# A change to a kernel

A Trainium2 kernel in raw Bass. Each change is traced through the code before it is run; then its result is given, and at the end why.

## The inputs

From the reference program:

~~~python
D_MODEL = 2048
BATCH = 1
SEQ = 256
DEPTH = 1
N_BRANCHES = 3
POOL_WINDOWS = (2, 4, 8, 16)
N_POOL_GROUPS = 4
POOL_DIM = D_MODEL // 2
POOL_GROUP_DIM = POOL_DIM // N_POOL_GROUPS
CONV_DIM = D_MODEL // 2
CONV_WIDTH = 3
N_HEADS = 8
HEAD_DIM = 128
N_KV_HEADS = 2
GROUP = N_HEADS // N_KV_HEADS
ATTN_DIM = N_HEADS * HEAD_DIM
IDX_HEADS = 16
IDX_DIM = 64
TOPK_MAX = 256
Q_BLOCK = 128
NUM_BUCKETS = 32
MAX_EXACT = NUM_BUCKETS // 2
MAX_DISTANCE = 128
BRANCH_DIM = D_MODEL // 2
MLP_HIDDEN = 4 * D_MODEL
NORM_EPS = 1e-6
IN_SPLITS = (POOL_DIM, CONV_DIM, CONV_DIM, CONV_DIM, ATTN_DIM, N_KV_HEADS * HEAD_DIM,
             N_KV_HEADS * HEAD_DIM, IDX_HEADS * IDX_DIM, IDX_DIM, IDX_HEADS)
IN_WIDTH = sum(IN_SPLITS)
CTX_LEN = 256
GRID_W = 64
ATT_W = (3 * D_MODEL) // 4
N_Q_HEADS = ATT_W // HEAD_DIM
N_KV_HEADS_2 = 4
Q_PER_KV = N_Q_HEADS // N_KV_HEADS_2
KV_W = N_KV_HEADS_2 * HEAD_DIM
FNET_W = D_MODEL // 4
N_FNET_GROUPS = 4
FNET_GROUP = FNET_W // N_FNET_GROUPS
def setup_inputs(seed=0):
    out = dict(first_inputs(seed))
    for name, value in second_inputs(seed + 1).items():
        if name != "x":
            out[name + "_2"] = value
    return out
def setup_inputs(seed=0):
    import zlib
    import numpy as np
    out = dict(_drawn_inputs(seed))
    spreads = {}
    factors = {'ctx_2': 5.758,
     'b_ada_2': 8.0,
     'norm_g_2': 8.0,
     'q_norm_g_2': 8.0,
     'k_norm_g_2': 8.0,
     'final_g_2': 5.563}
    for name, (base, spread) in spreads.items():
        noise = np.random.default_rng([zlib.crc32(name.encode()), seed]).standard_normal(out[name].shape)
        drawn = base * np.exp(spread * noise) if base else spread * noise
        out[name] = __import__('jax').numpy.asarray(drawn.astype(out[name].dtype))
    for name, factor in factors.items():
        out[name] = (out[name] * factor).astype(out[name].dtype)
    return out
~~~

## The kernel

This version passes the check below. Parts that the changes do not touch are left out, as marked.

~~~python
import math
from collections import defaultdict
from contextlib import ExitStack
import numpy as np
import concourse.bass as bass
from concourse import mybir
from concourse.alu_op_type import AluOpType as ALU
ACT = mybir.ActivationFunctionType
AX = mybir.AxisListType.X
F32 = mybir.dt.float32
F32R = mybir.dt.float32r
D = 2048
EPS = 1e-6
KC = 2
# ... lines 15 to 20 stand in the diff
TURN_QK = ((6, 7), (5, 7), (5, 7), (5, 7), (5, 4))
def constants():
    t = np.arange(256)
    onehot = np.zeros((32, 384), np.float32)
    for j in range(384):
        d = 255 - j
        if d >= 0:
            b = d if d < 16 else min(16 + int(math.log(d / 16) / math.log(8) * 16), 31)
            onehot[b, j] = 1.0
    cm = np.where(t[None, :] <= t[:, None], 0.0, -BIG)
    cm = cm.reshape(2, 128, 256).transpose(1, 0, 2).reshape(128, 512)
    inv = np.float32(10000.0) ** (-np.arange(32, dtype=np.float32) / np.float32(32))
    ang = np.stack([(t // 64).astype(np.float32)[:, None] * inv, (t % 64).astype(np.float32)[:, None] * inv], 1)
    co, si = np.cos(ang.astype(np.float64)), np.sin(ang.astype(np.float64))
    rc = np.tile(np.stack([co, co], 2).reshape(256, 128), (1, 4))
    rs = np.tile(np.stack([-si, si], 2).reshape(256, 128), (1, 4))
    rc = rc.reshape(2, 128, 512).transpose(1, 0, 2).reshape(128, 1024)
    rs = rs.reshape(2, 128, 512).transpose(1, 0, 2).reshape(128, 1024)
# ... lines 39 to 105 left out
def program(nc, a, out, scratch_e, scratch_x):
    ctx = ExitStack()
    with ctx:
# ... lines 109 to 120 left out
        ends = {j.end - 1: j for j in jobs}
# ... lines 122 to 136 left out
        pe_at, act_at, dve_at = defaultdict(list), defaultdict(list), defaultdict(list)
        def side(table, q, part, *arg):
            table[q].append((part, arg))
        side(pe_at, 6, "vectors_b")
        side(dve_at, 7, "vectors_b", 0)
        side(act_at, 10, "vectors_b")
        side(dve_at, 11, "vectors_b", 1)
        for tt in range(2):
            side(act_at, 8 + tt, "x0_square", tt)
            side(dve_at, 8 + tt, "x0_var", tt)
        side(dve_at, 10, "x0_diagonal")
        side(pe_at, 11, "x0_spread")
        side(dve_at, 11, "x0_spread")
        for p, q in enumerate((12, 15, 18, 20, 22, 25, 27, 29)):
            side(dve_at, q, "x0_norm", p)
            side(act_at, q + 1, "x0_high", p)
            side(dve_at, q + 2, "x0_low", p)
        for u in range(2, 8):
            side(pe_at, u - 1, "turn_x", u)
        for u in range(3, 8):
            side(act_at, u - 2, "turn_x", u)
            side(dve_at, u - 2, "turn_x", u)
        side(pe_at, 7, "bias_row")
        side(dve_at, 8, "bias_row")
        units = [(1, par, i) for i in range(4) for par in range(2)] + [(0, par, i) for i in range(2) for par in range(2)]
        for u in range(12):
            q = of["vw"].end + 1 + 4 * (u // 2)
            if u % 2 == 0:
                side(pe_at, q, "index_dots", u)
            side(act_at, q + 1, "index_relu", u)
            side(dve_at, q + 1 + 2 * (u % 2), "index_sum", u)
        for tt in range(2):
            for r in range(4):
                side(dve_at, of["vw"].end + 25 + 4 * tt + r, "top_rounds", tt, r)
        for g in range(4):
            q = of["vw"].end + 11 + 4 * g
            side(dve_at, q, "pool_window", g)
            side(pe_at, q + 2, "pool_weight", g)
            side(act_at, q + 3, "pool_scale", g)
            side(dve_at, q + 3, "pool_low", g)
        for b in range(2):
            for c in range(4):
                side(dve_at, of[f"cc{b}"].end + 1 + c, "conv_taps", b, c)
        for i in range(4):
            q = of["q1"].end + 2 + 10 * i
            for h in (2 * i, 2 * i + 1):
                side(pe_at, q, "scores1", h)
                side(dve_at, q + 1, "softmax1_max", h)
                side(act_at, q + 1, "softmax1_exp", h)
# ... lines 186 to 194 stand in the diff
                side(dve_at, ada_at[8 * j + 7] - 2 + f, "ada_quarters", j, f)
        side(pe_at, ada_at[63] + 2, "ada_fold")
        side(dve_at, ada_at[63] + 3, "ada_columns")
        for tt in range(2):
            side(dve_at, of["wo3"].end + tt, "x1_add", tt)
        for tt in range(2):
            q = of["wo1"].first + 7 + tt
            side(dve_at if tt else act_at, q, "ctx_norm", tt)
            q = of["wo3"].end + 1 + tt
            side(act_at, q, "x1_square", tt)
            side(dve_at, q, "row_var", 2, tt)
            side(dve_at, q + 1, "row_norm", 2, tt)
            q = of["dn33"].end + 1 + tt
            side(dve_at, q, "mlp_add", tt)
            q = of["dn33"].end + 2 + tt
            side(act_at, q, "x2_square", tt)
            side(dve_at, q, "row_var", 3, tt)
            side(dve_at, q + 1, "row_norm", 3, tt)
        for i in range(4):
            side(act_at, of["wo1"].first + 1 + i, "ctx_square", i)
        side(pe_at, of["wo1"].first + 5, "ctx_sums")
        side(dve_at, of["wo1"].first + 5, "ctx_var")
        for i in range(8):
            q = of["wo1"].first + 9 + i * 11 // 7
            side(dve_at, q, "ctx_turn", i)
            side(act_at, q + 1, "turn_x", 8 + i)
            side(dve_at, q + 2, "turn_x", 8 + i)
        for s, q0, n in ((2, of["kc"].first + 6, 2), (3, of["vc"].first + 7, 2)):
            for i in range(8):
                side(pe_at, q0 + i // 4 * (4 // n), "turn_x", 8 * s + i)
                side(act_at, q0 + i // n, "turn_x", 8 * s + i)
                side(dve_at, q0 + i // n, "turn_x", 8 * s + i)
        for s, name in enumerate(("kc", "k", "qq0", "qq1", "qq2")):
            q = of[name].end
            for tt in range(2):
                later = tt + (s >= 3)
                side(act_at, q + later, "scale_qk", s, tt)
                if s:
                    side(dve_at, q + later, "rotate", s, tt)
                side(pe_at, q + (7 if s == 3 else 5), "turn_qk", s, tt)
                side(act_at, q + (7 if s == 3 else 5), "turn_qk", s, tt)
                if s:
                    side(dve_at, q + (7 if s == 3 else 5), "turn_qk", s, tt)
        side(act_at, of["k"].end + 8, "split_kc")
        side(dve_at, of["k"].end + 9, "split_kc")
# ... lines 240 to 258 stand in the diff
            side(act_at, q + 1, "fourier_t", g)
            if g:
                side(act_at, q + 1, "fourier_d", g - 1)
            side(pe_at, q + 3, "fourier_d", g)
            dve_at[q + 4].insert(0, ("fourier_d", (g,)))
            if g == 3:
                side(act_at, q + 4, "fourier_d", g)
        top = [(nc.sbuf_base + 63) // 64 * 64]
        def at(name, shape, off, dt=F32):
            return nc.alloc_sbuf_tensor_at(name, shape, dt, offset=off)
        def sb(name, shape, dt=F32):
            size = 4 * int(np.prod(shape[1:]))
            t = at(name, shape, top[0], dt)
            top[0] += (size + 31) // 32 * 32
            return t
        raw = [sb(f"raw{i}", [128, KC, 512]) for i in range(NRAW)]
        def line(shift):
            top[0] += (shift - top[0]) % 256
# ... lines 277 to 291 left out
        tmp = [sb(f"tmp{i}", [128, 512]) for i in range(6)]
# ... lines 293 to 313 left out
        v1 = bg("v1", [128, 2, 256], 11)
# ... lines 315 to 329 left out
        yah, yal = bg("yah", [128, 8, 256], 52, F32R), bg("yal", [128, 8, 256], 60, F32R)
# ... lines 331 to 356 left out
        keyed = [at(f"keyed{e}", [128, 4, 256], tmp_at + 4096 * e) for e in range(2)]
# ... lines 358 to 365 left out
        hi_of = {"xr": op1h, "x0": op0h, "x1": op0h, "x2": op0h, "pool": op1h, "conv": op1h, "mix": op1h, "hid0": op1h, "hid1": op1h, "hid2": op1h,
                 "hid3": op1h, "att": op1h, "four": op1h, "ya": yah, "ctx": hch, "mg": mgh}
        lo_of = {"xr": op1l, "x0": op0l, "x1": op0l, "x2": op0l, "pool": op1l, "conv": op1l, "mix": op1l, "hid0": op1l, "hid1": op1l, "hid2": op1l,
                 "hid3": op1l, "att": op1l, "four": op1l, "ya": yal, "ctx": hcl, "mg": mgl}
        def x0t(k, n):
            return x0t_parts[0][:, k:k + n, :] if k < 12 else x0t_parts[1][:, k - 12:k - 12 + n, :]
        columns = {}
        used = [0]
        def col(name, n=2):
            if name not in columns:
                columns[name] = used[0]
                used[0] += n
                assert used[0] <= 420
            return stat[:, columns[name]:columns[name] + n]
        bank = [ctx.enter_context(nc.psum_tensor(f"ps{i}", [128, 512], F32)) for i in range(8)]
        def pair_of(job):
            return bank[2 * job.pair], bank[2 * job.pair + 1]
        def turned_x0(u, j):
# ... lines 384 to 389 stand in the diff
            return ctx.enter_context(nc.semaphore("s_" + name))
        s_raw = [sem(f"raw{i}") for i in range(NRAW)]
        s_hi, s_lo, s_pe = sem("chunk_high"), sem("chunk_low"), sem("chunk_done")
        s_pair = [sem("pair0_read"), sem("pair1_read")]
        s_ada, s_adam, s_adav, s_a5 = sem("ada_block"), [sem("gate_summed0"), sem("gate_summed1")], sem("gate_added"), sem("gate_bias")
        s_adaq, s_adaf = sem("ada_quarters"), sem("ada_folded")
        s_acol = sem("ada_columns")
        s_dve = sem("dve_step")
        s_const = sem("pool_constants")
        s_x = [sem(f"x_columns{i}") for i in range(2)]
        s_raw0a = sem("raw0_first_row")
        s_va, s_vg, s_vb, s_ident = sem("vectors_a"), sem("gate_vectors"), sem("vectors_b"), sem("ident")
        s_vst, s_vat, s_vsu, s_vbt, s_csig, s_csil = sem("va_turned"), sem("vat"), sem("vb_turned"), sem("vbt"), sem("c_sigmoid"), sem("c_silu")
        s_cm, s_gqk, s_oneh, s_relb, s_pm, s_pw = sem("cm"), sem("gqk"), sem("oneh"), sem("rel_bias"), sem("recip"), sem("pw")
        s_sumsq, s_var, s_rstd, s_rows = sem("row_squares"), sem("variance"), sem("rstd"), sem("rows_normed")
        s_o2first = sem("o2_first_rows")
        s_zero, s_turn0, s_x0s, s_x0h0, s_x0hi, s_oper0, s_lo0 = (
            sem("zeros"), sem("x0_turned"), sem("x0_gained"), sem("x0_high_first"), sem("x0_high"), sem("x_operand_first"), sem("chunk_low_first"))
# ... lines 408 to 412 left out
        s_v1 = sem("v1")
        s_winr, s_pwm, s_psc, s_phi, s_plo = sem("pool_window"), sem("pool_weight"), sem("pool_scaled"), sem("pool_high"), sem("pool_operand")
        s_cy, s_chi, s_clo = sem("conv_taps"), sem("conv_high"), sem("conv_operand")
        s_sc1, s_max1, s_exp1, s_p1, s_tr1, s_trr1, s_av1, s_yhi, s_ya = (
            sem("scores1"), sem("max1"), sem("exp1"), sem("prob1"), sem("prob1_turned"), sem("prob1_read"), sem("values1"), sem("ya_high"), sem("ya_operand"))
# ... lines 418 to 428 left out
        s_sc2, s_scr2, s_max2, s_peak2, s_less2, s_exp2, s_sum2, s_total2, s_share2, s_av2, s_atv, s_ahi, s_att = (
            sem("scores2"), sem("scores2_read"), sem("max2"), sem("max2_all"), sem("scores2_less"), sem("exp2"), sem("sum2"), sem("sum2_all"),
            sem("share2"), sem("values2"), sem("att_gated"), sem("att_high"), sem("att_operand"))
# ... lines 432 to 506 left out
        def _(pool):
# ... lines 508 to 546 left out
            pool.wait_ge(s_ya, 8)
# ... lines 548 to 599 left out
            pool.wait_ge(s_av2, 12)
# ... lines 601 to 620 left out
        def _(pe):
            def turn_x0_part(kt, ps):
                for tt in range(2):
                    mm = pe.transpose(ps[:, 128 * tt:128 * tt + 128], x0[:, tt, 128 * kt:128 * kt + 128], ident[:, :])
# ... lines 625 to 632 left out
            def turn_x(u):
# ... lines 634 to 638 left out
                ps = bank[4 + u % 4]
# ... lines 640 to 647 left out
                for i in range(4):
                    kt, tt = 2 * kp + i // 2, i % 2
                    mm = pe.transpose(ps[:, 128 * i:128 * i + 128], src[:, tt, 128 * kt:128 * kt + 128], ident[:, :])
# ... lines 651 to 666 left out
            def ctx_sums():
                pe.wait_ge(s_sumsq, 6)
                pe.wait_ge(s_ya, 8)
# ... lines 670 to 688 left out
                        if j == nh - 1:
                            mm.then_inc(s_idx, 1)
            def pool_weight(g):
                if g == 0:
                    pe.wait_ge(s_pw, 16)
                pe.wait_ge(s_winr, g + 1)
                if g:
                    pe.wait_ge(s_psc, 2 * g)
                for dt in range(2):
                    for ct in range(2):
                        mm = pe.matmul(bank[7][:, 256 * dt:256 * dt + 256], pw[:, g, ct, 128 * dt:128 * dt + 128],
                                       tmp[4][:, 256 * ct:256 * ct + 256], start=ct == 0, stop=ct == 1)
                mm.then_inc(s_pwm, 1)
            def scores1(h):
                ps = bank[4 + h % 2]
                if h == 0:
                    pe.wait_ge(s_pair[of["q0"].pair], of["q0"].after)
# ... lines 706 to 712 stand in the diff
                ps, p = bank[4 + h % 2], tmp[2 + 2 * (h % 2)]
                pe.wait_ge(s_p1, h + 1)
                for i in range(3):
# ... lines 716 to 726 stand in the diff
                pe.wait_ge(s_rot, 2 * s + tt + 1)
                if s == 0:
                    pe.wait_ge(s_turned, 15 + tt)
                elif s == 1:
                    pe.wait_ge(s_turned, 22 + 2 * tt)
                elif s == 2:
                    pe.wait_ge(s_qkl, 1 + tt)
                elif s == 3:
                    pe.wait_ge(s_scr2, 4)
                elif s == 4:
                    pe.wait_ge(s_scr2, 8)
                    pe.wait_ge(s_atv, 8)
                for h in range(4):
                    mm = pe.transpose(ps[:, 128 * h:128 * h + 128], t1[:, 128 * h:128 * h + 128], ident[:, :])
                mm.then_inc(s_qkt, 1)
            def scores2(h):
                e, kv = h % 2, h // 3
                if h in (0, 4, 8):
                    pe.wait_ge(s_qkl, 4 + h // 2)
                if h == 0:
                    pe.wait_ge(s_kcl, 1)
                    pe.wait_ge(s_turned, 24)
# ... lines 749 to 760 stand in the diff
                    mm = pe.matmul(ps, kl[:, kv, keys], qh, start=False, stop=True)
                mm.then_inc(s_sc2, 1)
            def values2(h):
                e, kv = h % 2, h // 3
                if h == 0:
                    pe.wait_ge(s_pair[of["vx"].pair], of["vx"].after)
                pe.wait_ge(s_exp2, h + 1)
                for st in range(4):
                    vv = vx if st < 2 else vc
                    mm = pe.matmul(bank[4][:, 256 * e:256 * e + 256], vv[:, st % 2, 128 * kv:128 * kv + 128], keyed[e][:, st, :],
                                   start=st == 0, stop=st == 3)
                mm.then_inc(s_av2, 1)
            def fourier_t(g):
                if g == 0:
                    pe.wait_ge(s_fft, 32)
                    pe.wait_ge(s_pair[of["ub"].pair], of["ub"].after)
                    pe.wait_ge(s_scr2, 8)
# ... lines 778 to 790 left out
            parts = {"turn_x": turn_x, "x0_spread": x0_spread, "vectors_b": vectors_b, "bias_row": bias_row, "ctx_sums": ctx_sums, "ada_fold": ada_fold, "index_dots": index_dots, "pool_weight": pool_weight,
                     "scores1": scores1, "turn1": turn1, "values1": values1, "turn_x": turn_x,
                     "turn_qk": turn_qk, "scores2": scores2, "values2": values2, "fourier_t": fourier_t, "fourier_d": fourier_d}
            def operand_wait(job, k):
# ... lines 795 to 802 left out
                elif job.x == "ya":
                    pe.wait_ge(s_ya, k + 2)
# ... lines 805 to 814 left out
            def chunk(q, tts=(0, 1), half=None):
# ... lines 816 to 827 left out
                for kk in range(KC):
# ... lines 829 to 832 left out
                    if job.mode == "T":
                        parts_of = [(banks[tt][:, 0:job.n], tt, 0, job.n) for tt in tts]
                        if job.name == "o23" and 1 in tts:
                            halves = [(banks[1][:, 0:256], 1, 0, 256), (bank[4][:, 0:256], 1, 256, 512)]
                            parts_of[-1:] = halves if half is None else halves[half:half + 1]
                        for o, tt, c0, c1 in parts_of:
                            rows = slice(tt, 256, 2) if job.name == "ub" else slice(128 * tt, 128 * tt + 128)
# ... lines 840 to 850 left out
                if half == 0:
# ... lines 852 to 869 left out
            assert not any(pe_at[q] for q in range(NQ - NSPL, NQ))
            for q in range(NQ - NSPL):
                for name, arg in pe_at[q]:
# ... lines 873 to 876 left out
            for half in range(2):
                for q in range(NQ - NSPL, NQ):
                    chunk(q, (1,), half)
        @block.scalar
        def _(act):
            act.dma_start(vst[0:64, :], a["norm_gains"].rearrange("l g (r c) -> (l g r) c", c=128)).then_inc(s_va, 16)
            def high_first(kk):
                act.wait_ge((s_raw0a, s_raw[0])[kk], 16)
                act.activation(whi["W"][0][:, kk, :], raw[0][:, kk, :], ACT.Copy).then_inc((s_hi0, s_hi)[kk], 1)
# ... lines 886 to 890 left out
            def x0_high(p):
                act.wait_ge(s_xn, p + 1)
                act.activation(op0h[:, 2 * p:2 * p + 2, :], x0t(2 * p, 2), ACT.Copy).then_inc(s_xnhi, 1)
            def high(q):
# ... lines 895 to 899 left out
                act.activation(whi[job.mode][q % NSPL][:, :, 0:job.n], raw[i][:, :, 0:job.n], ACT.Copy).then_inc(s_hi, 1)
            def square(src, junk, name, tt):
                act.activation(junk, src[:, tt, :], ACT.Square, accum_out=norm_col(name, tt)[0]).then_inc(s_sumsq, 1)
            def ctx_norm(tt):
                act.wait_ge(s_rstd, norm_no["ctx", 0])
                for b in range(4 * tt, 4 * tt + 4):
                    x = ctxs[:, :, b, :]
                    op = act.activation(x, x, ACT.Copy, scale=norm_col("ctx", 0)[1][:, b:b + 1])
# ... lines 908 to 930 left out
            def turn_x(u):
# ... lines 932 to 935 left out
                ps, tm = bank[4 + u % 4], tmp[2 + u % 2]
                if s == 1:
                    ps = ctxt[:, 2 * kp:2 * kp + 2, :].rearrange("p k t -> p (k t)")
# ... lines 939 to 945 left out
                for j in range(2):
# ... lines 947 to 949 left out
                    i = act.activation(tm[:, 256 * j:256 * j + 256], ps[:, 256 * j:256 * j + 256], ACT.Identity, bias=bias, scale=scale)
# ... lines 951 to 959 left out
            def pool_scale(g):
                act.wait_ge(s_pwm, g + 1)
                if g:
                    act.wait_ge(s_plo, g)
                for dt in range(2):
                    c = 2 * g + dt
                    act.activation(tmp[5][:, 256 * dt:256 * dt + 256], bank[7][:, 256 * dt:256 * dt + 256], ACT.Copy,
                                   scale=vbt[:, c:c + 1]).then_inc(s_psc, 1)
                act.wait_ge(s_psc, 2 * g + 2)
                act.activation(op1h[:, 2 * g:2 * g + 2, :], half(tmp[5]), ACT.Copy).then_inc(s_phi, 1)
            def softmax1_exp(h):
                p, st = tmp[2 + 2 * (h % 2)], col(f"a1_{h}", 8)
                act.wait_ge(s_max1, h + 1)
                for tt in range(2):
                    L = p[:, 0:128] if tt == 0 else p[:, 128:384]
                    act.activation(L, L, ACT.Exp, bias=st[:, 2 + tt:3 + tt], accum_out=st[:, 4 + tt:5 + tt]).then_inc(s_exp1, 1)
            def turn1(h):
# ... lines 977 to 984 stand in the diff
                act.wait_ge(s_rstd, norm_no[QK[s], tt])
                act.wait_ge(s_pair[job.pair], job.before + tt + 1)
                for h in range(4):
                    x = t1[:, 128 * h:128 * h + 128]
                    i = act.activation(x, x, ACT.Copy, scale=rs[:, h:h + 1])
                i.then_inc(s_rot if s == 0 else s_qks, 1)
            def turn_qk(s, tt):
                ps = bank[TURN_QK[s][tt]]
                dst = (ktc, ktx, qt, qt, qt)[s]
                h0 = (0, 0, 0, 4, 8)[s]
                act.wait_ge(s_qkt, 2 * s + tt + 1)
                act.activation(dst[:, h0:h0 + 4, 128 * tt:128 * tt + 128], ps[:, :].rearrange("p (h t) -> p h t", h=4), ACT.Copy).then_inc(s_qkr, 1)
            def split_kc():
                act.wait_ge(s_qkr, 4)
                act.activation(ktch, ktc[:, :, :], ACT.Copy).then_inc(s_kch, 1)
            def scores2(h):
                e = h % 2
                if h >= 2:
# ... lines 1003 to 1009 stand in the diff
                act.wait_ge(s_less2, h + 1)
                act.activation(p[:, :, :], p[:, :, :], ACT.Exp, scale=ATT_SCALE).then_inc(s_exp2, 1)
            def values2(h):
                act.wait_ge(s_atv, h + 1)
                act.activation(op1h[:, h, :], keyed[h % 2][:, 0, :], ACT.Copy).then_inc(s_ahi, 1)
            def fourier_t(g):
                act.wait_ge(s_ft, g + 1)
                if g:
                    act.wait_ge(s_fd, g)
                else:
                    act.wait_ge(s_max2, 8)
                act.activation(tmp[4][:, :], bank[6][:, :], ACT.Copy).then_inc(s_ftr, 1)
            def fourier_d(g):
                act.wait_ge(s_fv, g + 1)
                act.activation(op1h[:, 12 + g, :], tmp[5][:, 0:256], ACT.Copy).then_inc(s_fhi, 1)
            parts = {"x0_square": x0_square, "x0_high": x0_high, "vectors_b": vectors_b, "ctx_square": ctx_square, "ctx_norm": ctx_norm, "x1_square": x1_square, "x2_square": x2_square, "turn_x": turn_x, "index_relu": index_relu,
                     "pool_scale": pool_scale, "softmax1_exp": softmax1_exp,
                     "turn1": turn1, "values1": values1, "scale_qk": scale_qk, "turn_qk": turn_qk, "scores2": scores2, "softmax2_exp": softmax2_exp,
                     "values2": values2, "fourier_t": fourier_t, "fourier_d": fourier_d, "split_kc": split_kc}
            def ep_copy(job, b0, b1):
# ... lines 1030 to 1032 left out
                act.activation(qb[:, c:c + 2, :], half(b0), ACT.Copy).then_inc(s_pair[job.pair], 1)
            def ep_vw(job, b0, b1):
                for tt, b in ((0, b0), (1, b1)):
                    act.wait_ge(s_rstd, tt + 1)
                    act.activation(v1[:, tt, :], b[:, 0:256], ACT.Copy, scale=norm_col("x0", tt)[1]).then_inc(s_v1, 1)
            def ep_pool(job, b0, b1):
                for i, b in ((0, b0), (1, b1)):
                    act.activation(pu[job.arg][:, 2 * i:2 * i + 2, 8:264], half(b), ACT.Copy).then_inc(s_pair[job.pair], 1)
            def ep_cu(job, b0, b1):
                if job.arg:
                    act.wait_ge(s_pair[of["cb0"].pair], of["cb0"].after)
                for i, b in ((0, b0), (1, b1)):
                    act.activation(cu[:, 2 * i:2 * i + 2, :], half(b), ACT.Copy).then_inc(s_pair[job.pair], 1)
            def ep_cb(job, b0, b1):
                for i in range(2):
                    k = 8 + 4 * job.arg + 2 * i
                    act.wait_ge(s_pair[job.pair], job.before + i + 1)
                    act.activation(op1h[:, k:k + 2, :], half(tmp[2 + i]), ACT.Copy).then_inc(s_chi, 1)
# ... lines 1051 to 1065 left out
            def ep_br(job, b0, b1):
# ... lines 1067 to 1071 left out
                for i in range(2):
                    k = 4 * c + 2 * i
                    act.wait_ge(s_brm, 8 + 2 * c + i + 1)
                    act.activation(op1h[:, k:k + 2, :], mx[:, k:k + 2, :], ACT.Copy).then_inc(s_mixh, 1)
# ... lines 1076 to 1080 left out
            def ep_up(job, b0, b1):
# ... lines 1082 to 1091 left out
                for i in range(2):
# ... lines 1093 to 1098 left out
                    act.activation(op1h[:, k:k + 2, :], half(tmp[2 + u % 4]), ACT.Copy).then_inc(s_hhi, 1)
            def ep_dn(job, b0, b1):
                blk, c = job.arg
                for tt, b in ((0, b0), (1, b1)):
                    m = macc[:, tt, 512 * c:512 * c + 512]
                    if blk == 0:
                        if c == 0 and tt == 0:
                            act.wait_ge(s_turn, 16)
                        act.activation(m, b[:, :], ACT.Copy).then_inc(s_pair[job.pair], 1)
# ... lines 1108 to 1126 left out
            def ep_v(job, b0, b1):
                dst = {"vc": vc, "vx": vx, "ub": ub}[job.arg]
                for tt, b in ((0, b0), (1, b1)):
                    act.activation(dst[:, tt, :], b[:, :], ACT.Copy).then_inc(s_pair[job.pair], 1)
            def ep_silu(job, b0, b1):
                if job.arg == 0:
                    act.wait_ge(s_xw, 16)
                for i, b in ((0, b0), (1, b1)):
                    k = job.arg + 2 * i
                    act.activation(zs[:, k:k + 2, :], half(b), ACT.Sigmoid).then_inc(s_sig, 1)
            def ep_gate2(job, b0, b1):
# ... lines 1138 to 1141 left out
                else:
# ... lines 1143 to 1145 left out
                    if which == "b" and c == 1:
                        act.wait_ge(s_atv, 12)
# ... lines 1148 to 1150 left out
            def ep_pa(job, b0, b1):
                c = job.arg
                for i in range(2):
                    k = 4 * c + 2 * i
                    if k == 0:
                        act.wait_ge(s_av2, 12)
                        act.wait_ge(s_ft, 4)
                    act.wait_ge(s_mgv, 2 * c + i + 1)
                    act.activation(mgh[:, k:k + 2, :], ga[c % 2][:, 2 * i:2 * i + 2, :], ACT.Copy).then_inc(s_mghi, 1)
            def ep_o2(job, b0, b1):
# ... lines 1161 to 1171 left out
                if c == 3:
# ... lines 1173 to 1175 left out
                    act.activation(x, x, ACT.Copy, scale=norm_col("x3", 1)[1]).then_inc(s_fina, 1)
# ... lines 1177 to 1191 left out
            for q in range(NQ):
                for name, arg in act_at[q]:
# ... lines 1194 to 1196 left out
                if q in ends and ends[q].ep in eps:
                    if q < NQ - 1:
                        act.wait_ge(s_pe, q + 1)
                    eps[ends[q].ep](ends[q], *pair_of(ends[q]))
        @block.vector
        def _(v):
            own = Steps(s_dve)
            def low_first(kk):
                v.wait_ge((s_hi0, s_hi)[kk], 1)
                v.tensor_tensor(wlo["W"][0][:, kk, :], raw[0][:, kk, :], whi["W"][0][:, kk, :].bitcast(F32), ALU.subtract).then_inc((s_lo0, s_lo)[kk], 1)
            def low(q):
# ... lines 1208 to 1210 left out
                v.tensor_tensor(wlo[job.mode][q % NSPL][:, :, 0:job.n], x, h.bitcast(F32), ALU.subtract).then_inc(s_lo, 1)
# ... lines 1212 to 1253 left out
            def ctx_turn(i):
                k = slice(2 * i, 2 * i + 2)
# ... lines 1256 to 1265 left out
            def first_low(j):
                v.wait_ge(s_x0h0, j + 1)
                v.scalar_tensor_tensor(op1l[:, j, :], turned_x0(0, j), vat[:, j:j + 1], op1h[:, j, :].bitcast(F32),
                                       ALU.mult, ALU.subtract).then_inc((s_oper0, s_oper)[j], 1)
            def split_x0(u):
                k = slice(2 * u, 2 * u + 2)
# ... lines 1272 to 1274 left out
                v.tensor_tensor(op1l[:, k, :], x0t(2 * u, 2), op1h[:, k, :].bitcast(F32), ALU.subtract).then_inc(s_oper, 1)
            def turn_x(u):
# ... lines 1277 to 1280 left out
                h, l, x = (op0h, hch)[s == 1][:, k:k + 2, :], (op0l, hcl)[s == 1][:, k:k + 2, :], half(tmp[2 + u % 2])
# ... lines 1282 to 1286 left out
                v.tensor_tensor(l, x, h.bitcast(F32), ALU.subtract).then_inc(s_oper, 1)
# ... lines 1288 to 1310 left out
            def x0_low(p):
                k = slice(2 * p, 2 * p + 2)
                v.wait_ge(s_xnhi, p + 1)
                v.tensor_tensor(op0l[:, k, :], x0t(2 * p, 2), op0h[:, k, :].bitcast(F32), ALU.subtract).then_inc(s_xnop, 1)
# ... lines 1315 to 1368 left out
            def pool_window(g):
# ... lines 1370 to 1389 left out
                v.scalar_tensor_tensor(half(tmp[4]), x[:, :, 8:264], 1.0 / w, u[:, :, 8:264], ALU.mult, ALU.subtract).then_inc(s_winr, 1)
            def pool_low(g):
                v.wait_ge(s_phi, g + 1)
                v.tensor_tensor(op1l[:, 2 * g:2 * g + 2, :], half(tmp[5]), op1h[:, 2 * g:2 * g + 2, :].bitcast(F32), ALU.subtract).then_inc(s_plo, 1)
# ... lines 1394 to 1408 left out
            def softmax1_max(h):
                ps, p, st = bank[4 + h % 2], tmp[2 + 2 * (h % 2)], col(f"a1_{h}", 8)
# ... lines 1411 to 1414 left out
                    v.wait_ge(s_pwm, 4)
                if h >= 2:
                    v.wait_ge(s_tr1, h - 1)
                v.wait_ge(s_sc1, h + 1)
                for tt in range(2):
                    o, n = ((0, 128), (128, 384))[tt]
                    v.scalar_tensor_tensor(p[:, o:n], ps[:, o:n], ATT_SCALE, bt[:, h, 128 * (1 - tt):256], ALU.mult, ALU.add).then_inc(own.sem, own.up())
                for tt in range(2):
                    o, n = ((0, 128), (128, 384))[tt]
                    v.wait_ge(own.sem, own.n - 1)
                    v.tensor_tensor_reduce(p[:, o:n], p[:, o:n], mk[:, tt, 0:n - o], 1.0, -3e38, ALU.add, ALU.max, st[:, tt:tt + 1]).then_inc(own.sem, own.up())
                v.wait_ge(own.sem, own.n)
                v.tensor_scalar(st[:, 2:4], st[:, 0:2], -1.0, None, ALU.mult).then_inc(s_max1, 1)
            def softmax1_scale(h):
                p, st = tmp[2 + 2 * (h % 2)], col(f"a1_{h}", 8)
                v.wait_ge(s_exp1, 2 * h + 2)
                v.reciprocal(st[:, 6:8], st[:, 4:6]).then_inc(own.sem, own.up())
                v.wait_ge(own.sem, own.n)
                v.tensor_scalar(p[:, 0:128], p[:, 0:128], st[:, 6:7], None, ALU.mult)
# ... lines 1434 to 1440 stand in the diff
                v.tensor_reduce(quart[:, 0, :, :].rearrange("p f b -> p (f b)"), ident[:, :].rearrange("p (g i) -> p i g", g=4), AX, ALU.add).then_inc(own.sem, own.up())
                v.wait_ge(own.sem, own.n)
                v.tensor_copy(foldm[:, :].rearrange("p (g i) -> p g i", g=4),
                              quart[:, 0, :, :].rearrange("p f b -> p (f b)").unsqueeze(1).broadcast_to([128, 4, 32])).then_inc(own.sem, own.up())
                v.wait_ge(own.sem, own.n)
            def ada_quarters(j, f):
                v.wait_ge(s_ada, 8 * j + 8)
                if j + f:
                    v.wait_ge(s_adaq, 2 * j + f)
                v.transpose(bank[6][:, :], tmp[f][:, :]).then_inc(own.sem, own.up())
                v.wait_ge(own.sem, own.n)
                v.tensor_reduce(quart[:, j, f, :], bank[6][:, :].rearrange("p (b i) -> p b i", i=32), AX, ALU.add).then_inc(s_adaq, 1)
            def ada_columns():
                x = tmp[0][:, 0:256].rearrange("p (j f m g) -> p j f m g", j=8, f=2, m=4)
                v.wait_ge(s_adaf, 1)
                v.tensor_tensor(tmp[0][:, 0:256].rearrange("p (n g) -> p n g", g=4), bank[6][:, 0:256].rearrange("p (n g) -> p n g", g=4),
                                quad[:, :].unsqueeze(1).broadcast_to([128, 64, 4]), ALU.mult).then_inc(own.sem, own.up())
                v.wait_ge(own.sem, own.n)
# ... lines 1459 to 1488 left out
            def softmax2_max(h):
                e = h % 2
                v.wait_ge(s_scr2, h + 1)
# ... lines 1492 to 1498 left out
                v.tensor_tensor(half(tmp[4]), keyed[e][:, 0:2, :], keyed[e][:, 2:4, :], ALU.max).then_inc(own.sem, own.up())
                v.wait_ge(own.sem, own.n)
                v.tensor_tensor(peak[:, e, :], tmp[4][:, 0:256], tmp[4][:, 256:512], ALU.max).then_inc(s_max2, 1)
            def softmax2_less(h):
                e, p = h % 2, keyed[h % 2]
                v.wait_ge(s_peak2, h // 2 + 1)
                v.tensor_tensor(p[:, :, :], p[:, :, :], peak[:, e, :].unsqueeze(1).broadcast_to([128, 4, 256]), ALU.subtract).then_inc(s_less2, 1)
            def softmax2_sum(h):
# ... lines 1507 to 1511 left out
                elif h:
                    v.wait_ge(s_atv, h)
                v.tensor_tensor(peak[:, :, :], keyed[e][:, 0:2, :], keyed[e][:, 2:4, :], ALU.add).then_inc(own.sem, own.up())
                v.wait_ge(own.sem, own.n)
                v.tensor_tensor(total[:, e, :], peak[:, 0, :], peak[:, 1, :], ALU.add).then_inc(s_sum2, 1)
            def softmax2_share(i):
                job = of[f"za{i // 2}"]
                if i % 2 == 0:
                    v.wait_ge(s_pair[job.pair], job.after)
                v.wait_ge(s_total2, i + 1)
                v.reciprocal(total[:, :, :], total[:, :, :]).then_inc(own.sem, own.up())
                v.wait_ge(own.sem, own.n)
                v.tensor_tensor(total[:, :, :], total[:, :, :], zs[:, 2 * i:2 * i + 2, :], ALU.mult).then_inc(s_share2, 1)
                v.wait_ge(s_share2, i + 1)
            def turn_qk(s, tt):
                dst, h0, low = ((ktx, 0, ktxl), (qt, 0, qtl[0]), (qt, 4, qtl[1]), (qt, 8, qtl[2]))[s - 1]
                v.wait_ge(s_qkr, 2 * s + tt + 1)
                v.tensor_tensor(low[:, :, 128 * tt:128 * tt + 128], bank[TURN_QK[s][tt]][:, :].rearrange("p (h t) -> p h t", h=4),
                                dst[:, h0:h0 + 4, 128 * tt:128 * tt + 128].bitcast(F32), ALU.subtract).then_inc(s_qkl, 1)
            def split_kc():
                v.wait_ge(s_kch, 1)
                v.tensor_tensor(ktcl[:, :, :], ktc[:, :, :], ktch.bitcast(F32), ALU.subtract).then_inc(s_kcl, 1)
# ... lines 1534 to 1540 stand in the diff
                v.wait_ge(s_ahi, h + 1)
                v.tensor_tensor(op1l[:, h, :], x, op1h[:, h, :].bitcast(F32), ALU.subtract).then_inc(s_att, 1)
            def fourier_d(g):
                if g == 0:
                    v.wait_ge(s_pair[of["zb"].pair], of["zb"].after)
                    v.wait_ge(s_sum2, 8)
                else:
                    v.wait_ge(s_fhi, g)
                v.wait_ge(s_fd, g + 1)
                v.tensor_copy(tmp[5][:, 256:384], bank[7][:, 128:256]).then_inc(own.sem, own.up())
                v.wait_ge(own.sem, own.n)
                v.tensor_tensor(tmp[5][:, 0:128], bank[7][:, 0:128], tmp[5][:, 256:384], ALU.add).then_inc(own.sem, own.up())
                v.tensor_tensor(tmp[5][:, 128:256], bank[7][:, 0:128], tmp[5][:, 256:384], ALU.subtract).then_inc(own.sem, own.up())
                v.wait_ge(own.sem, own.n)
                v.tensor_tensor(tmp[5][:, 0:256], tmp[5][:, 0:256], zs[:, 12 + g, :], ALU.mult).then_inc(s_fv, 1)
                v.wait_ge(s_fhi, g + 1)
                v.tensor_tensor(op1l[:, 12 + g, :], tmp[5][:, 0:256], op1h[:, 12 + g, :].bitcast(F32), ALU.subtract).then_inc(s_four, 1)
            parts = {"x0_var": x0_var, "x0_diagonal": x0_diagonal, "x0_spread": x0_spread, "x0_norm": x0_norm, "x0_low": x0_low, "vectors_b": vectors_b, "bias_row": bias_row, "index_sum": index_sum, "top_rounds": top_rounds, "pool_window": pool_window, "pool_low": pool_low, "conv_taps": conv_taps,
                     "softmax1_max": softmax1_max, "softmax1_scale": softmax1_scale, "values1": values1, "fold_map": fold_map, "ada_quarters": ada_quarters,
                     "ada_columns": ada_columns, "ctx_var": ctx_var, "ctx_norm": ctx_norm, "ctx_turn": ctx_turn, "row_var": row_var, "row_norm": row_norm, "turn_x": turn_x, "x1_add": x1_add, "mlp_add": mlp_add,
                     "turn_qk": turn_qk, "split_kc": split_kc, "rotate": rotate, "softmax2_max": softmax2_max, "softmax2_less": softmax2_less, "softmax2_sum": softmax2_sum,
                     "softmax2_share": softmax2_share, "values2": values2, "values2_low": values2_low, "fourier_d": fourier_d}
            def ep_copy(job, b0, b1):
# ... lines 1564 to 1566 left out
                v.tensor_copy(qb[:, c:c + 2, :], half(b1)).then_inc(s_pair[job.pair], 1)
            def ep_kk(job, b0, b1):
                v.tensor_tensor(kt1[:, :, :], half(b0), spread.unsqueeze(1).broadcast_to([128, 2, 256]), ALU.mult).then_inc(s_pair[job.pair], 1)
# ... lines 1570 to 1574 left out
            def ep_cc(job, b0, b1):
# ... lines 1576 to 1579 left out
                for i, b in ((0, b0), (1, b1)):
                    v.tensor_tensor(cz[:, 2 * i:2 * i + 2, 2:258], half(b), cu[:, 2 * i:2 * i + 2, :], ALU.mult).then_inc(s_pair[job.pair], 1)
            def ep_cb(job, b0, b1):
# ... lines 1583 to 1586 left out
                for i, b in ((0, b0), (1, b1)):
                    v.tensor_tensor(half(tmp[2 + i]), half(b), cu[:, 2 * i:2 * i + 2, :], ALU.mult).then_inc(s_pair[job.pair], 1)
                for i in range(2):
                    k = 8 + 4 * blk + 2 * i
                    v.wait_ge(s_chi, 2 * blk + i + 1)
                    v.tensor_tensor(op1l[:, k:k + 2, :], half(tmp[2 + i]), op1h[:, k:k + 2, :].bitcast(F32), ALU.subtract).then_inc(s_clo, 1)
            def ep_br(job, b0, b1):
# ... lines 1594 to 1598 left out
                for i, b in ((0, b0), (1, b1)):
                    m, gg = mx[:, 4 * c + 2 * i:4 * c + 2 * i + 2, :], g[:, 2 * i:2 * i + 2, :]
                    if n == 0:
                        v.tensor_tensor(m, half(b), gg, ALU.mult).then_inc(s_pair[job.pair], 1)
                    else:
                        v.tensor_tensor(gg, half(b), gg, ALU.mult).then_inc(s_pair[job.pair], 1)
                        v.wait_ge(s_pair[job.pair], job.before + i + 1)
                        v.tensor_tensor(m, m, gg, ALU.add).then_inc(s_brm, 1)
                if n == 2:
                    for i in range(2):
                        k = 4 * c + 2 * i
                        v.wait_ge(s_mixh, 2 * c + i + 1)
                        v.tensor_tensor(op1l[:, k:k + 2, :], mx[:, k:k + 2, :], op1h[:, k:k + 2, :].bitcast(F32), ALU.subtract).then_inc(s_mix, 1)
# ... lines 1612 to 1623 left out
            def ep_up(job, b0, b1):
# ... lines 1625 to 1630 left out
                for i in range(2):
                    u, k = 8 * blk + 2 * c + i, 4 * c + 2 * i
                    v.wait_ge(s_hhi, u + 1)
                    v.tensor_tensor(op1l[:, k:k + 2, :], half(tmp[2 + u % 4]), op1h[:, k:k + 2, :].bitcast(F32), ALU.subtract).then_inc(s_hid, 1)
# ... lines 1635 to 1667 left out
            def ep_silu(job, b0, b1):
                n = SILU.index(job.name)
                for i, b in ((0, b0), (1, b1)):
                    z = zs[:, job.arg + 2 * i:job.arg + 2 * i + 2, :]
                    v.wait_ge(s_sig, 2 * n + i + 1)
                    v.tensor_tensor(z, half(b), z, ALU.mult).then_inc(s_pair[job.pair], 1)
            def ep_pb(job, b0, b1):
                c, gate = job.arg, of[f"gb{job.arg}"]
                v.wait_ge(s_pair[gate.pair], gate.after)
                for i, b in ((0, b0), (1, b1)):
                    g = gb[c % 2][:, 2 * i:2 * i + 2, :]
                    v.tensor_tensor(g, half(b), g, ALU.mult).then_inc(s_pair[job.pair], 1)
            def ep_pa(job, b0, b1):
# ... lines 1681 to 1683 left out
                for i, b in ((0, b0), (1, b1)):
                    g, m = ga[c % 2][:, 2 * i:2 * i + 2, :], gb[c % 2][:, 2 * i:2 * i + 2, :]
                    v.tensor_tensor(g, half(b), g, ALU.mult).then_inc(s_pair[job.pair], 1)
                    v.wait_ge(s_pair[job.pair], job.before + i + 1)
                    v.tensor_tensor(g, m, g, ALU.add).then_inc(s_mgv, 1)
                for i in range(2):
                    k = 4 * c + 2 * i
                    v.wait_ge(s_mghi, 2 * c + i + 1)
                    v.tensor_tensor(mgl[:, k:k + 2, :], ga[c % 2][:, 2 * i:2 * i + 2, :], mgh[:, k:k + 2, :].bitcast(F32), ALU.subtract).then_inc(s_mg, 1)
# ... lines 1693 to 1716 left out
            def ep_o2_last(job, b0, b1):
# ... lines 1718 to 1729 left out
                def columns(i):
                    cs, xs = slice(256 * i, 256 * i + 256), slice(1536 + 256 * i, 1792 + 256 * i)
# ... lines 1732 to 1770 left out
            for q in range(NQ):
# ... lines 1772 to 1777 left out
                if q == NQ - 1:
                    ep_o2_last(ends[q], *pair_of(ends[q]))
                elif q in ends and ends[q].ep in eps:
                    v.wait_ge(s_pe, q + 1)
                    eps[ends[q].ep](ends[q], *pair_of(ends[q]))
# ... lines 1783 to 1801 left out
~~~

## The check

Each version is built for the chip and then run in the instruction-level simulator with its race detector on. The run must end, and the outputs must be finite and agree with the reference within bounds. A version can fail by a data race, a semaphore race, a deadlock, NaN or inf, wrong values, a read of memory that it has not written, or a refusal by the build. The simulator fills memory that was never written with NaN and refuses most reads of bytes that still belong to an earlier tile.

## Change 1, to the kernel above

~~~diff
--- before.py
+++ after.py
@@ -15,6 +15,7 @@
 NRAW = 5
 NSPL = 4
 AHEAD = 3
+JOINED = (1, 2, 3, 5)
 ATT_SCALE = 128 ** -0.5
 BIG = 1e30
 SKEW = 128 * 513 + 384
@@ -186,9 +187,10 @@
                 side(dve_at, q + 2, "softmax1_scale", h)
                 side(pe_at, q + 5, "turn1", h)
                 side(act_at, q + 6, "turn1", h)
-                side(pe_at, q + 8, "values1", h)
-                side(act_at, q + 9, "values1", h)
-                side(dve_at, q + 9, "values1", h)
+            for h in (2 * i, 2 * i + 1):
+                side(pe_at, q + 10, "values1", h)
+                side(act_at, q + 11, "values1", h)
+                side(dve_at, q + 11, "values1", h)
         side(dve_at, 20, "fold_map")
         for j in range(8):
             for f in range(2):
@@ -240,19 +242,27 @@
         pairs2 = [of["za0"].first + i for i in (6, 17, 28, 39, 56, 67)]
         for i in range(6):
             q = pairs2[i]
+            if i in JOINED:
+                for h in (2 * i - 2, 2 * i - 1):
+                    side(pe_at, q, "values2", h)
+                    side(dve_at, q + 1, "values2", h)
+                    side(act_at, q + 1, "values2", h)
+                for h in (2 * i - 2, 2 * i - 1):
+                    side(dve_at, q + 1, "values2_low", h)
             for h in (2 * i, 2 * i + 1):
                 side(pe_at, q, "scores2", h)
                 side(act_at, q + 1, "scores2", h)
-                side(dve_at, q + 1, "softmax2_max", h)
+                side(dve_at, q + 2, "softmax2_max", h)
                 side(dve_at, q + 4, "softmax2_less", h)
                 side(act_at, q + 5, "softmax2_exp", h)
-                side(pe_at, q + 7, "values2", h)
                 side(dve_at, q + 6, "softmax2_sum", h)
             side(dve_at, q + 8, "softmax2_share", i)
-            for h in (2 * i, 2 * i + 1):
-                side(dve_at, q + 9, "values2", h)
-                side(act_at, q + 10, "values2", h)
-                side(dve_at, q + 10, "values2_low", h)
+            if i + 1 not in JOINED:
+                for h in (2 * i, 2 * i + 1):
+                    side(pe_at, q + 7, "values2", h)
+                    side(dve_at, q + 9, "values2", h)
+                    side(act_at, q + 10, "values2", h)
+                    side(dve_at, q + 10, "values2_low", h)
         for g in range(4):
             q = of["zb"].end + 2 + 3 * g
             side(pe_at, q, "fourier_t", g)
@@ -384,6 +394,9 @@
             if u == 0:
                 return bank[4 + j][:, 0:256]
             return bank[4 + (u + 1) % 4][:, 256 * j:256 * j + 256]
+        def scores_bank(h, j):
+            e = h % 2 if h // 2 not in JOINED else 1 - h % 2
+            return bank[4 + 2 * e + j]
         def half(ps):
             return ps[:, :].rearrange("p (k t) -> p k t", k=2)
         def sem(name):
@@ -706,7 +719,7 @@
                     pe.wait_ge(s_pair[of["q1"].pair], of["q1"].after)
                     pe.wait_ge(s_idxr, 12)
                 if h >= 2:
-                    pe.wait_ge(s_ya, h - 1)
+                    pe.wait_ge(s_trr1, h - 1)
                 pe.matmul(ps[:, 0:128], qb[:, h, 0:128], kt1[:, h // 4, 0:128], start=True, stop=True)
                 pe.matmul(ps[:, 128:384], qb[:, h, 128:256], kt1[:, h // 4, 0:256], start=True, stop=True).then_inc(s_sc1, 1)
             def turn1(h):
@@ -716,11 +729,13 @@
                     mm = pe.transpose(ps[:, 128 * i:128 * i + 128], p[:, 128 * i:128 * i + 128], ident[:, :])
                 mm.then_inc(s_tr1, 1)
             def values1(h):
-                ps, p, g = bank[4 + h % 2], tmp[3 + 2 * (h % 2)], h // 4
+                ps, p, g = bank[7][:, 256 * (h % 2):256 * (h % 2) + 256], tmp[3 + 2 * (h % 2)], h // 4
                 pe.wait_ge(s_trr1, h + 1)
                 if h == 0:
                     pe.wait_ge(s_v1, 2)
-                pe.matmul(ps[:, 0:256], v1[:, 0, 128 * g:128 * g + 128], p[:, 0:256], start=True, stop=False)
+                else:
+                    pe.wait_ge(s_ya, h - h % 2)
+                pe.matmul(ps, v1[:, 0, 128 * g:128 * g + 128], p[:, 0:256], start=True, stop=False)
                 pe.matmul(ps[:, 128:256], v1[:, 1, 128 * g:128 * g + 128], p[:, 256:384], start=False, stop=True).then_inc(s_av1, 1)
             def turn_qk(s, tt):
                 ps, t1 = bank[TURN_QK[s][tt]], tmp[4 + tt] if s == 0 else rot[tt]
@@ -749,12 +764,15 @@
                 elif h == 8:
                     pe.wait_ge(s_four, 4)
                 if h >= 2:
-                    pe.wait_ge(s_scr2, h - 1)
-                    if e == 0:
-                        pe.wait_ge(s_atv, h)
+                    pe.wait_ge(s_scr2, h - e)
+                joined = h // 2 in JOINED
+                if h and e == 0 and not joined:
+                    pe.wait_ge(s_atv, h)
                 qh, ql = qt[:, h, :], qtl[h // 4][:, h % 4, :]
-                for st in range(4):
-                    keys, ps = slice(128 * (st % 2), 128 * (st % 2) + 128), bank[4 + 2 * e + st // 2][:, 256 * (st % 2):256 * (st % 2) + 256]
+                for st in (2, 3, 0, 1):
+                    if st == 0 and e == 1 and joined:
+                        pe.wait_ge(s_atv, h - 1)
+                    keys, ps = slice(128 * (st % 2), 128 * (st % 2) + 128), scores_bank(h, st // 2)[:, 256 * (st % 2):256 * (st % 2) + 256]
                     kh, kl = ((ktx, ktxl), (ktch, ktcl))[st // 2]
                     pe.matmul(ps, kh[:, kv, keys], qh, start=True, stop=False)
                     pe.matmul(ps, kh[:, kv, keys], ql, start=False, stop=False)
@@ -977,8 +995,8 @@
                 act.wait_ge(s_tr1, h + 1)
                 act.activation(tmp[3 + 2 * (h % 2)][:, 0:384], bank[4 + h % 2][:, 0:384], ACT.Copy).then_inc(s_trr1, 1)
             def values1(h):
-                act.wait_ge(s_av1, h + 1)
-                act.activation(yah[:, h, :], bank[4 + h % 2][:, 0:256], ACT.Copy).then_inc(s_yhi, 1)
+                act.wait_ge(s_av1, h - h % 2 + 2)
+                act.activation(yah[:, h, :], bank[7][:, 256 * (h % 2):256 * (h % 2) + 256], ACT.Copy).then_inc(s_yhi, 1)
             def scale_qk(s, tt):
                 job, rs = of[QK[s]], norm_col(QK[s], tt)[1]
                 t1 = tmp[4 + tt] if s == 0 else rot[tt]
@@ -1003,7 +1021,7 @@
                     act.wait_ge(s_att, h - 1)
                 act.wait_ge(s_sc2, h + 1)
                 for i in range(2):
-                    op = act.activation(keyed[e][:, 2 * i:2 * i + 2, :], half(bank[4 + 2 * e + i]), ACT.Copy)
+                    op = act.activation(keyed[e][:, 2 * i:2 * i + 2, :], half(scores_bank(h, i)), ACT.Copy)
                 op.then_inc(s_scr2, 1)
             def softmax2_exp(h):
                 p = keyed[h % 2]
@@ -1434,7 +1452,7 @@
                 v.tensor_scalar(p[:, 128:384], p[:, 128:384], st[:, 7:8], None, ALU.mult).then_inc(s_p1, 1)
             def values1(h):
                 v.wait_ge(s_yhi, h + 1)
-                v.tensor_tensor(yal[:, h, :], bank[4 + h % 2][:, 0:256], yah[:, h, :].bitcast(F32), ALU.subtract).then_inc(s_ya, 1)
+                v.tensor_tensor(yal[:, h, :], bank[7][:, 256 * (h % 2):256 * (h % 2) + 256], yah[:, h, :].bitcast(F32), ALU.subtract).then_inc(s_ya, 1)
             def fold_map():
                 v.wait_ge(s_ident, 16)
                 v.tensor_reduce(quad[:, :], ident[:, :].rearrange("p (g i) -> p g i", g=4), AX, ALU.add).then_inc(own.sem, own.up())
@@ -1534,7 +1552,7 @@
             def values2(h):
                 e = h % 2
                 x = keyed[e][:, 0, :]
-                v.wait_ge(s_av2, h + 1)
+                v.wait_ge(s_av2, h - e + 2)
                 v.tensor_tensor(x, bank[4][:, 256 * e:256 * e + 256], total[:, e, :], ALU.mult).then_inc(s_atv, 1)
             def values2_low(h):
                 x = keyed[h % 2][:, 0, :]
~~~

### Trace

1. Hunks, in order.
- `JOINED = (1, 2, 3, 5)` is a new constant.
- First attention: `values1` moves to PE q+10 and ACT/DVE q+11.
- Second attention: for i in JOINED, the previous pair's `values2` goes to PE `q` and DVE/ACT q+1. `softmax2_max` moves to q+2.
- `scores_bank` swaps banks 4,5 with 6,7 for joined pairs.
- PE `scores1` waits `s_trr1` instead of `s_ya`.
- PE `values1` writes halves of bank 7 and waits `s_ya, h - h % 2`.
- PE `scores2` has new waits, the order (2,3,0,1), and a wait on `s_atv` in mid-head.
- ACT `values1` waits for both heads and reads bank 7. ACT `scores2` reads `scores_bank`.
- DVE `values1` reads bank 7. DVE `values2` waits `s_av2, h - e + 2`.

2. `scores1` at h=2 needs `s_trr1` 1. ACT has then copied bank 4 of head 0, and softmax read it earlier. At h=7 it needs 6, so head 5's bank 5 is read. tmp[3] and tmp[5]: does ACT `turn1(2)` overwrite tmp[3] before `values1(0)` has read it? It waits `s_tr1` 3. `values1(0)` stands in the PE list before `scores1(2)`, since iteration i appends at q+10 before iteration i+1 appends at the same index. The Trainium skill's tensor page has MATMULs complete in program order, so the wait covers the read.

3. Bank 7 against the pool branch: `pool_scale(3)` reads bank 7 at `vw.end`+26. The pool-weight wait `v.wait_ge(s_pwm, 4)` sits in `softmax1_max`, so PE `pool_weight(3)` at `vw.end`+25 precedes PE `turn1(0)` at `q1.end`+7. Hence `pool_scale(3)` is at or before ACT's `turn1(0)` at `q1.end`+8, and it was appended first. ACT is FIFO, so `s_trr1` 1 follows that read.

4. `values1` inside bank 7: heads 0 and 1 are written one after the other. ACT waits `s_av1` 2 for both, and heads 2 and 3 wait `s_ya` 2. Writes against reads are therefore ordered, and each accumulation group closes before the next `start`.

Can ACT `values1(1)` and DVE `values1(0)` read bank 7 together? DVE needs only `s_yhi` 1, and ACT goes straight on to head 1, so nothing orders these two reads. The Trainium skill's PSUM page says even read against read on one bank and quadrant collides on silicon. No bytes are written, so whether the check reports it is not settled by the printed lines. It stays open.

5. Coverage of `values2`: heads 0,1 at pair 1; 2,3 at pair 2; 4,5 at pair 3; 6,7 at pair 3 + 7; 8,9 at pair 5; 10,11 at pair 5 + 7. Each occurs once, in order.

6. Banks of the second attention. Head 0 uses 4,5 and head 1 uses 6,7. `values2(0)` writes bank 4 after `s_exp2` 1. That follows `s_less2`, `s_peak2` 1 and both `s_max2`, hence `s_scr2` 2, so bank 4 has been read.

Head 2 then takes 7 then 6, with `s_scr2` 2. Head 3 takes 5, waits `s_atv` 2, and takes 4. DVE reads bank 4 only after `s_av2` 2, so no PE write overlaps it. Head 7 waits `s_atv` 6 and head 11 waits 10. Head 8, not joined, waits `s_atv` 8. `turn_qk` s=3 uses banks 5 and 7 after `s_scr2` 4, and `s_qkl` 6 holds head 4. The bank hazards close.

7. `keyed`: ACT `scores2(2)` waits `s_att` 1. `values2_low(0)` runs at DVE q+1 after ACT's `values2(0)`, which precedes ACT `scores2(2)` in its list. `total` is rewritten at q+6, after DVE `values2` at q+1, whose reads `softmax2_sum` waits for with `v.wait_ge(s_atv, h)`. Both close.

8. The mid-head wait is new in kind: PE at index `q` now waits for DVE work listed at index q+1. Does anything hold DVE between those indices until PE finishes index `q`?
- PE's loop starts with `for name, arg in pe_at[q]:`, so the parts precede that index's chunk.
- DVE ends an index with `elif q in ends and ends[q].ep in eps:` and `v.wait_ge(s_pe, q + 1)`, which needs chunk `q`.
- So a joined `q` that is the last chunk of a job with a DVE epilogue makes a cycle.

9. Which joined indices are job ends? `ends = {j.end - 1: j ...}`. With KC = 2 and 2048 input rows, a job has 16/2 = 8 chunks. Jobs with fewer rows in this stretch would consume `att` or `four`. Those operands are complete only after later heads or after the Fourier parts, so they cannot lie before offset 40. Counted from `of["za0"].first`, ends fall at 7, 15, 23, 31, 39. The joined offsets are 17, 28, 39 and 67, and 39 is one of these ends.

10. Whose end is offset 39? The job list is left out, but the schedule pins `zb`. PE `fourier_t(0)` at `zb.end + 2` waits `s_scr2` 8, so in the passing code it must come after `scores2(7)` at 39, and `zb.end` is at least 37. `scores2(8)` at 56 waits `s_four` 4, so PE `fourier_d(3)` at `zb.end + 14` must be no later than 56, and `zb.end` is at most 42. The only multiple of 8 is 40, so `zb`'s last chunk is offset 39. `zb` fills `zs[:, 12 + g]`, the work of `ep_silu`, whose DVE half multiplies `half(b)` and raises `s_pair`. DVE therefore waits there.

11. Run by hand at offset 39. PE does `values2(4)`, `values2(5)`, `scores2(6)`, then `scores2(7)` for st 2 and 3. At st 0 it meets `pe.wait_ge(s_atv, h - 1)`, that is 6. `s_atv` 5 and 6 come from DVE `values2(4)` and `values2(5)`, listed at offset 40. DVE at offset 39 waits for `s_pe` to count chunk 39. PE issues chunk 39 only after `pe_at` of 39 is finished. Neither moves. Before the change `scores2(7)` at this index waited only on `s_scr2`, and `scores2(6)` on `s_atv` 6 from offset 37, so the cycle is new.

12. Offsets 17, 28 and 67: 17 and 28 are not ends, as 17 mod 8 = 1 and 28 mod 8 = 4. DVE reaching the next index asks at most for earlier chunks, if its parts precede its `low` call; that order is left out. 67 lies past the point of the stop.

13. Weighing. The cycle at offset 39 holds on every schedule and rests on the printed loops plus the derived end of `zb`. The unordered reads of bank 7 in step 4 are met earlier, but only as two reads. The forecast is that PE, at head 7's wait on `s_atv`, and DVE, at `zb`'s epilogue, will wait on each other for ever.

Verdict before the run: it deadlocks (chance of passing: 11 in 100).

### Result

The version failed with a data race.

~~~text
PsumBankConflict: PSUM bank conflict (core 0): DVE READ(ps7) and the earlier Activation READ(ps7) both use PSUM bank 7, partitions 0-31, and nothing orders them: the earlier instruction is Activation instruction #214 and engine DVE is only synchronized with Activation instructions through #213.
Prior Instruction I-19569 : ACT Activation wait:S[s_values1]>=2 out=[dt.float32r@yah_115_set+256:[[2048, 128], [1, 256]]] in=[dt.float32@ps7_set+256:[[512, 128], [1, 256]], 0, 1, 0] func=ActivationFunctionType.Copy  update:S[s_ya_high]++1
Current Instruction I-23237 : DVE TensorTensor wait:S[s_ya_high]>=1 out=[dt.float32r@yal_116_set:[[2048, 128], [1, 256]]] in=[dt.float32@ps7_set:[[512, 128], [1, 256]], dt.float32@yah_115_set:[[2048, 128], [1, 256]]] op=AluOpType.subtract  update:S[s_ya_operand]++1
~~~

## Trying a fix

Step 4 found this: `I-19569`, Activation #214, is ACT `values1(1)`; `I-23237`, DVE `values1(0)`, knows only #213 through `s_ya_high` 1. Both read `ps7`. DVE must wait for the pair's copies. Steps 8 to 11's cycle needs DVE `values2` at `q`.

~~~diff
--- before.py
+++ after.py
@@ -246,5 +246,5 @@
                 for h in (2 * i - 2, 2 * i - 1):
                     side(pe_at, q, "values2", h)
-                    side(dve_at, q + 1, "values2", h)
+                    side(dve_at, q, "values2", h)
                     side(act_at, q + 1, "values2", h)
                 for h in (2 * i - 2, 2 * i - 1):
@@ -1452,5 +1452,5 @@
                 v.tensor_scalar(p[:, 128:384], p[:, 128:384], st[:, 7:8], None, ALU.mult).then_inc(s_p1, 1)
             def values1(h):
-                v.wait_ge(s_yhi, h + 1)
+                v.wait_ge(s_yhi, h - h % 2 + 2)
                 v.tensor_tensor(yal[:, h, :], bank[7][:, 256 * (h % 2):256 * (h % 2) + 256], yah[:, h, :].bitcast(F32), ALU.subtract).then_inc(s_ya, 1)
             def fold_map():
~~~

DVE reads bank 7 only after both ACT copies, and the next pair's writes wait for both DVE reads. At offset 39, DVE now multiplies heads 4 and 5 before `zb`'s epilogue, so PE's wait for `s_atv` 6 can end. The joined schedule stays. Unprinted users of bank 7 or of `tmp` during the later `values1`, and other parts listed at the same indices, remain the risk; a pass is more likely than not. Chance of passing: 79 in 100.

The patched version passed the check.

The pass confirms that the patched waits order every bank 7 read the check saw; the version was not run on a chip. This is a cure. The overlap that it gives up, of DVE's first subtraction with ACT's second copy, is the collision itself. The statement before the patch that the cycle "needs DVE `values2` at `q`" is too wide: by steps 9 to 11 offset 39 needs the move, and by step 12 offsets 17 and 28 do not, if DVE's parts precede its `low` call, an order that is left out. Step 12 does not decide offset 67, where a job may have fewer chunks. All four were moved. No run tested that hunk alone, so it is not proven.

## Why change 1 failed

The deciding rule is in the Trainium skill's PSUM page: two engines may not use one bank and quadrant unordered, reads against reads included, even at disjoint columns. Before the change these lines read `bank[4 + h % 2]`, so the two heads of a pair had different banks. A chip would be harmed whenever the two reads overlap: `PSUM_COLLISION`, and mostly wrong data for the readers.

The trace in hindsight. Step 4 found the exact pair, then left it open: "No bytes are written, so whether the check reports it is not settled by the printed lines." The result counts a PSUM bank conflict between two reads as a data race, and the skill page quoted in that very step counts two reads as a collision. Running `s_yhi` for head 0 (DVE released at 1, ACT free to start head 1) was enough, with that page's rule, to call the reads a hazard.

Step 13 repeated the error by ranking the reads below the cycle although it called them "met earlier".

The cycle of steps 8 to 11 holds on recounting: offset 39, `s_atv` 6 wanted, DVE `values2` listed at 40 behind `zb`'s epilogue. The job list is left out, so the end of `zb` at that offset and its epilogue are derived, not read. No run showed it, since the race stopped the failing version first. The patched version does not have it: it lists that DVE work at `q`, ahead of the epilogue. Step 10's upper bound is one too high: `scores2(8)` is appended at offset 56 before the Fourier parts, so PE `fourier_d(3)` must lie before 56 and `zb.end` is at most 41; 40 still follows.

To carry over. When a change packs two results into halves of one PSUM bank, check each reader's wait against the other engine's read of the other half. On trn2 reads of one bank and quadrant by two different engines need an order just as a write and a read do.
